# A change to a kernel

A Trainium2 kernel in raw Bass. Each change is traced through the code before it is run; then its result is given, and at the end why.

## The inputs

From the reference program:

~~~python
D_MODEL = 1024
BATCH = 1
SEQ = 256
DEPTH = 1
CHUNK = 64
D_CONV = D_MODEL
CONV_WIDTH = 31
D_SGU = D_MODEL
SGU_BLOCK = 128
SGU_GROUPS = 8
SGU_GROUP_DIM = D_SGU // SGU_GROUPS
D_IN = 2 * D_CONV + 2 * D_SGU + 2 * D_MODEL
SPLITS = (D_CONV, 2 * D_CONV, 2 * D_CONV + 2 * D_SGU, 2 * D_CONV + 2 * D_SGU + D_MODEL)
N_EXPERTS = 32
TOP_K = 4
D_EXPERT = D_MODEL
SWIGLU_LIMIT = 7.0
SWIGLU_ALPHA = 1.702
MOE_BLOCK = 128
LN_EPS = 1e-5
DEEPNORM_ALPHA = float((2 * DEPTH) ** 0.25)
DEEPNORM_BETA = float((8 * DEPTH) ** -0.25)
DEPTH_2 = 2
N_MIXERS = 2
N_POOL_LAYERS = (DEPTH_2 + 1) // 2
N_GDN_LAYERS = DEPTH_2 // 2
PLE_DIM = 256
D_FF = 4 * D_MODEL
POOL_WINDOWS = (2, 4, 8, 16)
N_POOL_GROUPS = len(POOL_WINDOWS)
POOL_GROUP = D_MODEL // N_POOL_GROUPS
GDN_HEADS = 8
GDN_HEAD_DIM = 128
GDN_KEY_DIM = GDN_HEADS * GDN_HEAD_DIM
GDN_VAL_DIM = GDN_HEADS * GDN_HEAD_DIM
GDN_CONV_DIM = 2 * GDN_KEY_DIM + GDN_VAL_DIM
CONV_WIDTH_2 = 4
RMS_EPS = 1e-6
L2_EPS = 1e-6
def setup_inputs(seed=0):
    out = dict(first_inputs(seed))
    for name, value in second_inputs(seed + 1).items():
        if name != "x":
            out[name + "_2"] = value
    return out
def setup_inputs(seed=0):
    import zlib
    import numpy as np
    out = dict(_drawn_inputs(seed))
    spreads = {}
    factors = {'b_mod': 4.473,
     'b_in': 8.0,
     'conv_b': 8.0,
     'ln_a_g': 8.0,
     'ln_a_b': 33.121,
     'b_a': 23.851,
     'ln_v_g': 8.0,
     'ln_v_b': 38.342,
     'b_s': 7.676,
     'b_b': 25.721,
     'b_out': 8.0,
     'b_router': 22.125,
     'b_gu': 8.0,
     'b_dn': 8.0,
     'post2_b': 3.048,
     'pool_b_2': 4.198,
     'gdn_norm_w_2': 25.824,
     'ple_gate_b_2': 8.0}
    for name, (base, spread) in spreads.items():
        noise = np.random.default_rng([zlib.crc32(name.encode()), seed]).standard_normal(out[name].shape)
        drawn = base * np.exp(spread * noise) if base else spread * noise
        out[name] = __import__('jax').numpy.asarray(drawn.astype(out[name].dtype))
    for name, factor in factors.items():
        out[name] = (out[name] * factor).astype(out[name].dtype)
    return out
~~~

## The kernel

This version passes the check below. Parts that the changes do not touch are left out, as marked.

~~~python
from contextlib import ExitStack
# ... lines 2 to 7 stand in the diff
ACT = mybir.ActivationFunctionType
AX = mybir.AxisListType
P = 128
BANKS = 8
# ... lines 12 to 17 stand in the diff
PE_OVER = ("gathered", "gate", "up", "spread_T", "act_T0", "act_T1", "down", "scattered")
DVE_MAIN = ("gate_min", "next_slots0", "next_slots1", "spread0", "spread1", "gated", "up_clip", "act0", "act1",
            "next_tokens", "next_row", "act_T0", "act_T1")
# ... lines 21 to 23 left out
def build(nc, A, out):
    S, D = A["x"].shape[1], A["x"].shape[2]
    NT = S // P
    ND = D // P
    NH = D // BANK
    TAPS = A["conv_w"].shape[1]
    PADC = TAPS - 1
    NE = A["w_router"].shape[2]
# ... lines 32 to 35 left out
    ALPHA2 = 4.0 ** 0.25
    LIMIT, SWIGLU = 7.0, 1.702
    WINDOWS = (2, 4, 8, 16)
    HEADS = A["gdn_a_log_2"].shape[1]
    DFF = A["mlp_w1_2"].shape[2]
    GTAPS = A["gdn_conv_2"].shape[1]
    NBLK = S // BLK
    assert NT == 2 and D == 1024 and HEADS == ND and NG == ND and NE == 32
    ctx = ExitStack()
    with ctx:
        def sb(name, shape, dt=F32):
# ... lines 47 to 54 stand in the diff
        cols = sb("cols", [P, BANK])
        ident = sb("ident", [P, P])
        ones = sb("ones", [P, P])
        minus_half = sb("minus_half", [P, 8])
        before = sb("before", [P, P])
# ... lines 60 to 85 left out
        sm = sb("sm", [P, 16, NT, HEADS])
        alog_bc = sb("alog_bc", [P, HEADS])
        dt_bc = sb("dt_bc", [P, HEADS])
        normw_bc = sb("normw_bc", [P, P])
        w_ba = sb("w_ba", [P, ND, 2 * HEADS])
        banks = [ctx.enter_context(nc.psum_tensor(f"bank{i}", [P, BANK], F32)) for i in range(BANKS)]
        def a(i, w=1):
            return area[:, i * 2048:(i + w) * 2048]
        def feat(i):
            return a(i).rearrange("p (m t) -> p m t", t=S)
        def tok(i):
# ... lines 97 to 103 stand in the diff
            return [unit(w, kq, c) for c0 in cs for kq in range(2) for c in range(c0, c0 + 4)]
        def slabs(w, cs):
            return [unit(w, kq, c) for c in cs for kq in range(w.shape[0] // (UK * P))]
        w_mod, w_in = A["w_mod"][0], A["w_in"][0]
        gdn_in, gdn_out = A["gdn_w_in_2"][0], A["gdn_w_out_2"][0]
        C = D // BANK
        stream = []
        def add(name, units):
            stream.extend((name, u) for u in units)
        add("mod1", fours(w_mod, (0,)))
        add("a_gate", slabs(w_in, range(C, 2 * C)))
# ... lines 115 to 123 left out
        PRE = len(stream)
        assert PRE % RING == 0
        for i in range(2):
            if i == 1:
                add("qkv", slabs(gdn_in, range(0, 3 * C)))
                add("z", slabs(gdn_in, range(3 * C, 4 * C)))
                add("gdn_out", slabs(gdn_out, range(C)))
            add(f"gate{i}", slabs(A["ple_gate_w_2"][i], range(C)))
            add(f"w1_{i}", slabs(A["mlp_w1_2"][i], range(DFF // BANK)))
            add(f"w2_{i}", [unit(A["mlp_w2_2"][i], kq, c) for kq in range(DFF // (UK * P)) for c in range(C)])
        first_unit = {}
        for n, (name, _) in enumerate(stream):
            first_unit.setdefault(name, n)
        EXPERT = [("gu", kq, c) for pair in (0, 2) for kq in range(2) for c in (pair, pair + 1)] + \
                 [("dn", kq, c) for kq in range(2) for c in range(2)]
# ... lines 139 to 148 stand in the diff
                total[0] += 1
            first_group[name] = total[0]
            total[0] += n
# ... lines 152 to 194 left out
        def G(name, i=0):
            return first_group[name] + i
        def bank(g):
            return banks[g % BANKS]
        used, at = {}, [0] * BANKS
# ... lines 200 to 214 left out
        def claim(pe, g):
            if used[g] > 1:
                pe.wait_ge(bank_free[g % BANKS], used[g] - 1)
        def full(eng, g):
            eng.wait_ge(bank_full[g % BANKS], used[g])
        def emptied(eng, g):
            eng.wait_ge(bank_free[g % BANKS], used[g])
        def fills(ins, g):
            ins.then_inc(bank_full[g % BANKS], 1)
        def empties(ins, g):
# ... lines 225 to 230 stand in the diff
        ws_in = sem("ws_in")
        rows_in = sem("rows_in")
        bc_in = sem("bc_in")
# ... lines 234 to 243 left out
        hid_ready = sem("hid_ready")
# ... lines 245 to 310 left out
        class Steps:
            def __init__(self, sem_, main, over, base):
                self.sem, self.base, self.over_len = sem_, base, len(over)
                self.per = len(main) + (NBLK - 1) * len(over)
                self.main = {n: (NBLK - 1) * len(over) + i + 1 for i, n in enumerate(main)}
                self.over = {n: i + 1 for i, n in enumerate(over)}
            def did(self, eng, where, step):
                e, b = where
                if isinstance(b, int):
                    eng.wait_ge(self.sem, e * self.per + (self.base + self.main[step]))
                else:
                    eng.wait_ge(self.sem, e * self.per + b * self.over_len +
                                (self.base - self.over_len + self.over[step]))
            def started(self, eng, where):
                e, b = where
                if isinstance(b, int):
                    eng.wait_ge(self.sem, e * self.per + (self.base + (NBLK - 1) * self.over_len))
                else:
                    eng.wait_ge(self.sem, e * self.per + b * self.over_len + (self.base - self.over_len))
# ... lines 330 to 332 left out
        def experts(eng, steps, overflow, last_block):
            with eng.Fori(0, NE) as e:
                n_tok = eng.value_load(counts[0:1, bass.ds(e, 1)], min_val=0, max_val=S)
                with eng.Fori(1, NBLK) as b:
                    with eng.If(n_tok - b * BLK > 0):
                        overflow((e, b))
                    with eng.Else():
                        steps.started(eng, (e, b))
                        eng.sem_inc(steps.sem, steps.over_len)
                last_block((e, 0))
        block = ctx.enter_context(nc.Block())
        @block.sync
# ... lines 345 to 352 stand in the diff
                    sp.wait_ge(w_used, n - RING + 1)
                sp.dma_start(ring[:, s, :, :], stream[n][1]).then_inc(w_full[s], 16)
            def expert_source(u, e):
                kind, kq, c = EXPERT[u]
                w = A["w_gu"] if kind == "gu" else A["w_dn"]
                w = w[0, bass.ds(e, 1), :, :] if not isinstance(e, int) else w[0, e:e + 1, :, :]
                return w[:, UK * P * kq:UK * P * (kq + 1), BANK * c:BANK * (c + 1)]\
                    .rearrange("o (k p) n -> p (o k) n", p=P)
            for n in range(PRE):
                load(n)
            for u in range(NU):
                if u < RING:
                    sp.wait_ge(w_used, PRE - RING + u + 1)
                elif u == RING:
                    sp.wait_ge(areas_free, 1)
                sp.dma_start(eslot[u], expert_source(u, 0)).then_inc(w_full[u], 16)
            with sp.Fori(1, NE) as e:
                for u in range(NU):
                    sp.wait_ge(w_used, e * NU + (PRE - NU + u + 1))
                    sp.dma_start(eslot[u], expert_source(u, e)).then_inc(w_full[u], 16)
            for n in range(PRE, len(stream)):
                load(n)
            sp.wait_ge(x_ready, 5)
            sp.dma_start(out[0].rearrange("(t p) d -> p t d", p=P), x_tok).then_inc(out_done, 16)
            sp.wait_ge(out_done, 16)
        @block.gpsimd
        def _(pool):
            n = [0]
            def link(ins):
                n[0] += 1
                ins.then_inc(pool_step, 1)
                pool.wait_ge(pool_step, n[0])
# ... lines 385 to 393 left out
            def inverse_root(t):
                roots[0] += 1
                pool.wait_ge(root_asked, roots[0])
                nc.gpsimd.tensor_tensor(t, t, minus_half[:, 0:t.shape[1]], ALU.pow).then_inc(root_given, 1)
# ... lines 398 to 438 left out
            late = [0]
            def load(*pairs):
                for dst, src in pairs:
                    late[0] += 16
                    pool.dma_start(dst, src).then_inc(late_in, 16)
                pool.wait_ge(late_in, late[0])
# ... lines 445 to 489 left out
        def _(pe):
            mm = nc.tensor.matmul
            owed = [False]
            def settle(ins):
                if owed[0]:
                    ins.then_inc(w_used, 1)
                    owed[0] = False
# ... lines 497 to 505 left out
            def unit_ready(n):
                pe.wait_ge(w_full[slot_of(n)], landed_count(n))
                return ring[:, slot_of(n), :, :]
            def feature_major(name, gname, xT, n_slab):
                n0 = first_unit[name]
                for s in range(n_slab):
                    u = [unit_ready(n0 + 2 * s), unit_ready(n0 + 2 * s + 1)]
                    for q in range(2):
                        g = G(gname, 2 * s + q)
                        claim(pe, g)
                        for m in range(2):
                            for k in range(ND):
                                c = (2 * q + m) * P
                                ins = mm(bank(g)[:, m * S:(m + 1) * S], u[k // UK][:, k % UK, c:c + P],
                                         xT[:, k, :], start=k == 0, stop=k == ND - 1)
                                settle(ins)
                                if q == 1 and m == 1 and k == UK - 1:
                                    ins.then_inc(w_used, 1)
                        fills(ins, g)
                    owed[0] = True
            def token_major(name, gname, lhs, n_slab, bias=None):
                n0 = first_unit[name]
                for s in range(n_slab):
                    u = [unit_ready(n0 + 2 * s), unit_ready(n0 + 2 * s + 1)]
                    for t in range(NT):
                        g = G(gname, NT * s + t)
                        claim(pe, g)
                        if bias is not None:
                            mm(bank(g)[:, :], ones[0:1, :], bias[0:1, BANK * s:BANK * (s + 1)],
                               start=True, stop=False)
                        for k in range(ND):
                            ins = mm(bank(g)[:, :], lhs(k, t), u[k // UK][:, k % UK, :],
                                     start=k == 0 and bias is None, stop=k == ND - 1)
                            settle(ins)
                            if t == NT - 1 and k == UK - 1:
# ... lines 541 to 546 stand in the diff
                for q in range(4):
                    transposed(G(gname, q), [(src[:, t, (2 * q + m) * P:(2 * q + m + 1) * P], m * S + t * P)
                                             for m in range(2) for t in range(NT)])
            def to_tokens(gname, src, wait=None):
                for hf in range(NH):
                    for t in range(NT):
                        if wait:
                            wait(hf)
                        transposed(G(gname, NT * hf + t),
                                   [(src[:, 4 * hf + m, t * P:(t + 1) * P], m * P) for m in range(4)])
# ... lines 557 to 569 left out
            def modulation(name, rounds):
                for r in range(rounds):
                    g = G(name, r)
                    claim(pe, g)
                    for kq in range(2):
                        n0 = first_unit[name] + 8 * r + 4 * kq
                        u = [unit_ready(n0 + j) for j in range(4)]
                        for k in range(UK):
                            for j in range(4):
# ... lines 579 to 581 left out
                                if k == UK - 1 and not (kq == 1 and j == 3):
                                    ins.then_inc(w_used, 1)
# ... lines 584 to 628 left out
            to_tokens("y_tok", feat(7), wait=lambda hf: (emptied(pe, G("w_out", 2 * hf)),
# ... lines 630 to 677 left out
            def gate_or_up(e, bk, u0, part, x, last):
# ... lines 679 to 682 left out
                for kt in range(ND):
                    for hf in range(2):
# ... lines 685 to 691 left out
                        elif kt % UK == UK - 1 and last:
                            ins.then_inc(w_used, 1)
            def weights(e, u):
                pe.wait_ge(w_full[u], e * 16 + (16 * (PRE // RING if u < RING else 0) + 16))
# ... lines 696 to 707 left out
            def down(w, last):
                for n, kt in enumerate((0, 1, 4, 5, 2, 3, 6, 7)):
                    if n % 4 == 0:
                        DV.did(pe, w, f"act_T{n // 4}")
                    for hf in range(2):
# ... lines 713 to 718 left out
                        if kt in (3, 7) and last:
                            ins.then_inc(w_used, 1)
# ... lines 721 to 746 left out
            def last_block(w):
# ... lines 748 to 751 left out
                scatter(spread_T, y_blk).then_inc(w_used, 1)
                gate_or_up(e, bU, 4, 1, xg, True)
                DV.did(pe, w, "next_slots1")
                gather(slots).then_inc(w_used, 1)
# ... lines 756 to 761 left out
            pe.wait_ge(moe_act, AC.base + NE * AC.per)
# ... lines 763 to 783 left out
            for gi in range(4):
                g = G("pool", gi)
                claim(pe, g)
                for m in range(2):
                    for k in range(2):
                        ins = mm(bank(g)[:, m * S:(m + 1) * S], pw[:, gi, k, m * P:(m + 1) * P],
                                 pooled[:, 2 * gi + k, :], start=k == 0, stop=k == 1)
                fills(ins, g)
            for gi in range(4):
                emptied(pe, G("pool", gi))
            to_tokens("pool_tok", feat(7))
            def ffn(i):
                pe.wait_ge(x_ready, 2 + 2 * i)
                to_features(f"xT_{i}", x_tok)
                pe.wait_ge(late_in, 192 + 48 * i)
                pt = area[:, 8 * 2048:8 * 2048 + 512].rearrange("p (t c) -> p t c", t=NT)
                transposed(G(f"pT_{i}"), [(pt[:, t, m * P:(m + 1) * P], m * S + t * P)
# ... lines 801 to 809 stand in the diff
                for s in range(NH):
                    for t in range(NT):
                        g = G(f"proj_{i}", NT * s + t)
                        claim(pe, g)
                        for k in range(2):
# ... lines 815 to 837 stand in the diff
                                ins.then_inc(w_used, 1)
                        if kq == KQ - 1:
                            owed[0] = True
            ffn(0)
            pe.wait_ge(x_ready, 3)
# ... lines 843 to 868 stand in the diff
            ev = [0]
            def dve_step_ready():
                ev[0] += 1
                pe.wait_ge(gdn_dve, ev[0])
            def heads(name, fn, qs=(0, 1), at=0, ready=None):
                for q in qs:
                    g = G(name, at + q)
                    if ready:
                        ready(q)
                    claim(pe, g)
# ... lines 879 to 890 left out
            for n in range(NT):
# ... lines 892 to 932 left out
                for c in range(2):
# ... lines 934 to 940 left out
                    def o_of(bk, i, h):
                        if not first:
                            mm(bk[r, i * P:(i + 1) * P], H["qdT"][:, h, r], H["state"][:, h, :],
                               start=True, stop=False)
                        return mm(bk[r, i * P:(i + 1) * P], H["qkT"][r, h, r], H["u"][r, h, :],
                                  start=first, stop=True)
                    if 2 * n + c < 3:
                        heads(f"S.{n}.{c}", lambda bk, i, h: mm(
                            bk[:, i * P:(i + 1) * P], kd[r, h, :], H["u"][r, h, :], start=True, stop=True))
                    heads(f"o.{n}.{c}", o_of)
                dve_step_ready()
# ... lines 952 to 959 stand in the diff
            f = nc.scalar.activation
            n = [0]
            def link(ins):
                n[0] += 1
                ins.then_inc(act_step, 1)
                act.wait_ge(act_step, n[0])
            def load(dst, src, s):
                act.dma_start(dst, src).then_inc(s, 16)
# ... lines 968 to 1035 left out
            def act_block(w, st, y):
# ... lines 1037 to 1039 left out
                f(st, banks[4][:, 0:S], ACT.Copy).then_inc(moe_act, 1)
                if isinstance(w[1], int):
                    act.wait_ge(w_used, w[0] * NU + (PRE + NU))
                else:
                    PE.did(act, w, "down")
# ... lines 1045 to 1077 stand in the diff
            act.wait_ge(cpad_ready, 1)
# ... lines 1079 to 1085 stand in the diff
                    g = G(f"qkv{s}", q)
                    full(act, g)
                    empties(f(cp[:, s % 2, 2 * q:2 * q + 2, 3:3 + S],
# ... lines 1089 to 1100 stand in the diff
            link(f(s_["ea"][:, 0, :], alog_bc[:, :], ACT.Exp))
            f(s_["sp"], s_["abs"], ACT.Ln, bias=1.0).then_inc(gdn_act, 1)
            ev = [2]
# ... lines 1104 to 1106 left out
            def copy_heads(name, dst):
                for q in range(2):
                    g = G(name, q)
                    full(act, g)
                    empties(f(dst[:, 4 * q:4 * q + 4, :],
                              bank(g)[:, :].rearrange("p (h d) -> p h d", d=P), ACT.Copy), g)
            for n_ in range(NT):
# ... lines 1114 to 1122 left out
                copy_heads(f"qT.{n_}", H["qT"])
                copy_heads(f"kbT.{n_}", H["kbT"])
                copy_heads(f"X1.{n_}", H["X"])
                for s in range(1, 6):
                    copy_heads(f"T{s}.{n_}", H["T"])
                copy_heads(f"u.{n_}", H["u"])
                copy_heads(f"wT.{n_}", H["wT"])
                for c in range(2):
                    r = slice(c * KCH, (c + 1) * KCH)
                    for q in range(2):
                        g = G(f"o.{n_}.{c}", q)
# ... lines 1134 to 1140 stand in the diff
            v = nc.vector
            n = [0]
            def link(ins):
                n[0] += 1
                ins.then_inc(dve_step, 1)
                dve.wait_ge(dve_step, n[0])
# ... lines 1147 to 1249 left out
            for nm, i in (("w_b", 7), ("w_a", 6)):
                for q in range(4):
# ... lines 1252 to 1262 left out
                    if nm == "w_a":
                        emptied(dve, g)
                        emptied(dve, G("w_b", q))
                        v.tensor_tensor(feat(6)[:, 2 * q:2 * q + 2, :], feat(6)[:, 2 * q:2 * q + 2, :],
                                        feat(7)[:, 2 * q:2 * q + 2, :], ALU.add).then_inc(m_ready, 1)
            dve.wait_ge(m_ready, 4)
            for q in range(4):
                g = G("w_out", q)
                full(dve, g)
                for m in range(2):
                    mi = 2 * q + m
                    ins = v.tensor_scalar(feat(7)[:, mi, :], bank(g)[:, m * S:(m + 1) * S], col("b_out", mi),
                                          modc[:, 16 + mi:17 + mi], ALU.add, ALU.mult)
# ... lines 1276 to 1283 stand in the diff
                        xs = x_tok[:, t, hf * BANK:(hf + 1) * BANK]
                        empties(v.scalar_tensor_tensor(xs, xs, alpha, bank(g)[:, :], ALU.mult, ALU.add), g)
                for i in range(4):
                    emptied(dve, G(gname, i))
            residual("y_tok", ALPHA1)
            layer_norm(x_tok, lambda: tick(bc_used))
            moments(x_tok)
            for t in range(NT):
                link(normalised(tok(3), x_tok, t))
# ... lines 1293 to 1295 left out
            for r in range(3):
                ps = slice(NE * r, NE * (r + 1))
                for hf in range(2):
                    cs = slice(hf * 1024, (hf + 1) * 1024)
# ... lines 1300 to 1377 left out
            def gated_and_up(w):
# ... lines 1379 to 1383 left out
                for i in range(2):
                    cs = slice(i * 256, (i + 1) * 256)
# ... lines 1386 to 1430 left out
            for t in range(NT):
                for hf in range(NH):
                    g = G("moe", 2 * t + hf)
                    full(dve, g)
                    cs = slice(hf * BANK, (hf + 1) * BANK)
# ... lines 1436 to 1443 left out
            W = PADC + S
# ... lines 1445 to 1450 left out
            for gi, w in enumerate(WINDOWS):
# ... lines 1452 to 1461 left out
                xs = apad[:, m0:m0 + 2, PADC:W]
# ... lines 1463 to 1470 left out
            for gi in range(4):
                g = G("pool", gi)
                full(dve, g)
                for m in range(2):
                    mi = 2 * gi + m
                    ins = v.tensor_scalar(feat(7)[:, mi, :], bank(g)[:, m * S:(m + 1) * S], col("pool_b", mi),
                                          col("pool_scale", mi), ALU.add, ALU.mult)
                    if m == 0:
                        link(ins)
                empties(ins, g)
# ... lines 1481 to 1486 stand in the diff
                        emptied(dve, G(f"gate_{i}", NT * s + t))
                        g = G(f"proj_{i}", NT * s + t)
# ... lines 1489 to 1498 stand in the diff
                        g = G(f"w2_{i}", NT * s + t)
                        full(dve, g)
                        cs = slice(s * BANK, (s + 1) * BANK)
                        empties(v.tensor_tensor(pe_part[:, t, cs], bank(g)[:, :], pe_part[:, t, cs], ALU.add), g)
                        emptied(dve, g)
                        link(v.scalar_tensor_tensor(x_tok[:, t, cs], x_tok[:, t, cs], ALPHA2, pe_part[:, t, cs],
# ... lines 1505 to 1510 stand in the diff
            def qkv_tokens(s):
                for t in range(NT):
                    g = G(f"qkvT{s}", t)
                    full(dve, g)
# ... lines 1515 to 1520 stand in the diff
                    emptied(dve, G(f"qkv{s}", q))
                for j in range(GTAPS):
                    for m in range(4):
                        w = col("gdn_conv", j * 3 * ND + 4 * s + m)
                        src, dst = cp[:, s % 2, m, j:j + S], sl[s % 2][:, m, :]
                        if j == 0:
                            ins = v.tensor_scalar(dst, src, w, None, ALU.mult)
                        else:
                            ins = v.scalar_tensor_tensor(dst, src, w, dst, ALU.mult, ALU.add)
# ... lines 1530 to 1537 stand in the diff
            link(v.tensor_copy(s_["b"], ba[:, :, 0:HEADS]))
            empties(v.tensor_tensor(s_["al"], ba[:, :, HEADS:2 * HEADS],
                                    dt_bc[:, :].unsqueeze(1).to_broadcast([P, NT, HEADS]), ALU.add), g)
# ... lines 1541 to 1548 left out
            link(v.scalar_tensor_tensor(s_["sp"], s_["al"], 0.0, s_["sp"], ALU.max, ALU.add))
# ... lines 1550 to 1560 left out
            for n_ in range(NT):
# ... lines 1562 to 1617 left out
                link(v.tensor_tensor(H["XT"], ident[:, :].unsqueeze(1).to_broadcast([P, HEADS, P]), H["M"],
                                     ALU.subtract))
# ... lines 1620 to 1622 left out
                for s in range(1, 6):
                    if s < 5:
                        for q in range(2):
# ... lines 1626 to 1631 stand in the diff
                        for i, dst in todo:
                            g = G(f"XX{s}.{n_}", i)
                            full(dve, g)
                            d4 = dst[:, 4 * q:4 * q + 4, :]
                            empties(v.tensor_tensor(d4, d4, bank(g)[:, :].rearrange("p (h d) -> p h d", d=P),
                                                    ALU.subtract), g)
                            emptied(dve, g)
                tick(gdn_dve)
                for c in range(2):
                    r = slice(c * KCH, (c + 1) * KCH)
# ... lines 1642 to 1678 left out
                link(v.tensor_tensor(H["o"], H["o"], normw_bc[:, :].unsqueeze(1).to_broadcast([P, HEADS, P]),
                                     ALU.mult))
                for i in range(NT * NH):
# ... lines 1682 to 1691 stand in the diff
    import numpy as np
    import concourse.bacc as bacc
    from concourse.bass_utils import run_bass_kernel_spmd
    nc = bacc.Bacc("TRN2", target_bir_lowering=False, num_devices=1)
    arrays, A = {}, {}
    for name, value in inputs.items():
        array = np.ascontiguousarray(value)
        arrays[f"in_{name}"] = array
        A[name] = nc.dram_tensor(f"in_{name}", array.shape, mybir.dt.from_np(array.dtype), kind="ExternalInput").ap()
    out = nc.dram_tensor("out", inputs["x"].shape, F32, kind="ExternalOutput").ap()
# ... lines 1702 to 1704 left out
~~~

## The check

Each version is built for the chip and then run in the instruction-level simulator with its race detector on. The run must end, and the outputs must be finite and agree with the reference within bounds. A version can fail by a data race, a semaphore race, a deadlock, NaN or inf, wrong values, a read of memory that it has not written, or a refusal by the build. The simulator fills memory that was never written with NaN and refuses most reads of bytes that still belong to an earlier tile.

## Change 1, to the kernel above

~~~diff
--- before.py
+++ after.py
@@ -2,6 +2,7 @@
 import concourse.bass as bass
 from concourse import mybir
 F32 = mybir.dt.float32
+F32R = mybir.dt.float32r
 BF16 = mybir.dt.bfloat16
 I32 = mybir.dt.int32
 ALU = mybir.AluOpType
@@ -12,6 +13,8 @@
 BANK = 512
 UK = 4
 RING = 10
+RING2 = 4
+SPLITS = 3
 KCH = 64
 BLK = 64
 PE_MAIN = ("gate", "scattered", "up", "next_gathered", "act_T0", "act_T1", "spread_T")
@@ -47,8 +50,12 @@
             return ctx.enter_context(nc.sbuf_tensor(name, shape, dt))
         def sem(name):
             return ctx.enter_context(nc.semaphore(name))
+        ring_base = -(-nc.sbuf_base // 32) * 32
         ring = sb("ring", [P, RING, UK, BANK])
+        ring_r = nc.alloc_sbuf_tensor_at("ring_r", [P, RING, UK, BANK], F32R, offset=ring_base)
+        area_base = -(-nc.sbuf_base // 32) * 32
         area = sb("area", [P, 11 * 2048])
+        area_r = nc.alloc_sbuf_tensor_at("area_r", [P, 11 * 2048], F32R, offset=area_base)
         apad = sb("apad", [P, ND, PADC + S])
         gain_bc = sb("gain_bc", [P, D])
         bias_bc = sb("bias_bc", [P, D])
@@ -97,7 +104,14 @@
             return a(i).rearrange("p (t d) -> p t d", d=D)
         def half(i, j):
             return area[:, i * 2048 + j * 1024:i * 2048 + (j + 1) * 1024].rearrange("p (h d) -> p h d", d=P)
+        def feat_r(i):
+            return area_r[:, i * 2048:(i + 1) * 2048].rearrange("p (m t) -> p m t", t=S)
+        def tok_r(i):
+            return area_r[:, i * 2048:(i + 1) * 2048].rearrange("p (t d) -> p t d", d=D)
         x_tok = tok(0)
+        X_HIGH, X_LOW = 1, 9
+        HID = 2
+        HID_HIGH = (10, 7, 8, X_HIGH)
         def unit(w, kq, c):
             return w[UK * P * kq:UK * P * (kq + 1), BANK * c:BANK * (c + 1)].rearrange("(k p) n -> p k n", p=P)
         def fours(w, cs):
@@ -139,10 +153,32 @@
         NU = len(EXPERT)
         extra = [a(9).rearrange("p (k n) -> p k n", n=BANK), a(10).rearrange("p (k n) -> p k n", n=BANK)]
         eslot = [ring[:, u, :, :] if u < RING else extra[u - RING] for u in range(NU)]
+        LATE = {name: n - PRE for name, n in first_unit.items() if n >= PRE}
         def slot_of(n):
-            return (n if n < PRE else n - PRE) % RING
+            return n % RING if n < PRE else (n - PRE) % RING2
         def landed_count(n):
-            return 16 * (n // RING + 1) if n < PRE else 16 * (PRE // RING + NE + (n - PRE) // RING + 1)
+            return 16 * (n // RING + 1) if n < PRE else 16 * (PRE // RING + NE + (n - PRE) // RING2 + 1)
+        def unit_high(i):
+            return ring_r[:, RING2 + 2 * (i % SPLITS), :, :]
+        def unit_low(i):
+            return ring_r[:, RING2 + 2 * (i % SPLITS) + 1, :, :]
+        assert RING2 + 2 * SPLITS == RING
+        def split_unit(eng, i, part):
+            raw = ring[:, i % RING2, :, :]
+            if part == "high":
+                eng.wait_ge(w_full[i % RING2], landed_count(PRE + i))
+                eng.wait_ge(w_used, PRE + NU * NE + max(i - SPLITS + 1, 0))
+                nc.scalar.activation(unit_high(i), raw, ACT.Copy).then_inc(w_high, 1)
+            else:
+                eng.wait_ge(w_high, i + 1)
+                nc.vector.tensor_tensor(unit_low(i), raw, unit_high(i), ALU.subtract).then_inc(w_split, 1)
+        class Splitter:
+            def __init__(self, eng, part):
+                self.eng, self.part, self.next = eng, part, 0
+            def below(self, end):
+                for i in range(self.next, min(end, len(stream) - PRE)):
+                    split_unit(self.eng, i, self.part)
+                self.next = max(self.next, end)
         first_group, total = {}, [0]
         def group(name, n, align=None):
             while align is not None and total[0] % BANKS != align:
@@ -225,6 +261,9 @@
             ins.then_inc(bank_free[g % BANKS], 1)
         w_full = [sem(f"w_full{u}") for u in range(NU)]
         w_used = sem("w_used")
+        w_high, w_split = sem("w_high"), sem("w_split")
+        x_high = sem("x_high")
+        hid_high = sem("hid_high")
         root_asked, root_given = sem("root_asked"), sem("root_given")
         x_in = sem("x_in")
         packs_in = sem("packs_in")
@@ -345,8 +384,8 @@
         def _(sp):
             def load(n):
                 s = slot_of(n)
-                if n >= PRE + RING:
-                    sp.wait_ge(w_used, NU * NE + n - RING + 1)
+                if n >= PRE + RING2:
+                    sp.wait_ge(w_split, n - PRE - RING2 + 1)
                 elif n >= PRE:
                     sp.wait_ge(w_used, PRE + NU * (NE - 1) + (n - PRE) + 1)
                 elif n >= RING:
@@ -541,6 +580,60 @@
                                 ins.then_inc(w_used, 1)
                         fills(ins, g)
                     owed[0] = True
+            def late_unit(i):
+                pe.wait_ge(w_split, i + 1)
+                return unit_high(i), unit_low(i)
+            def three(out_, a_, b_, start, stop):
+                ins = mm(out_, a_[0], b_[0], start=start, stop=False)
+                settle(ins)
+                mm(out_, a_[0], b_[1], start=False, stop=False)
+                return mm(out_, a_[1], b_[0], start=False, stop=stop)
+            def parts_of(xs, *at):
+                return tuple(x[(slice(None),) + at] for x in xs)
+            def feature_major_late(name, gname, xs, slab, gi):
+                gs = [G(gname, gi), G(gname, gi + 1)]
+                for h in range(2):
+                    i = LATE[name] + 2 * slab + h
+                    u = late_unit(i)
+                    for q in range(2):
+                        if h == 0:
+                            claim(pe, gs[q])
+                        for m in range(2):
+                            c = (2 * q + m) * P
+                            for k in range(UK):
+                                ins = three(bank(gs[q])[:, m * S:(m + 1) * S],
+                                            parts_of(u, k, slice(c, c + P)),
+                                            parts_of(xs, UK * h + k, slice(None)),
+                                            h == 0 and m == 0 and k == 0, h == 1 and m == 1 and k == UK - 1)
+                        if h == 1:
+                            fills(ins, gs[q])
+                    if h == 0:
+                        ins.then_inc(w_used, 1)
+                    else:
+                        owed[0] = True
+            def token_major_late(name, gname, lhs, n_slab, bias=None):
+                for s in range(n_slab):
+                    for h in range(2):
+                        u = late_unit(LATE[name] + 2 * s + h)
+                        for t in range(NT):
+                            g = G(gname, NT * s + t)
+                            if h == 0:
+                                claim(pe, g)
+                                if bias is not None:
+                                    mm(bank(g)[:, :], ones[0:1, :], bias[0:1, BANK * s:BANK * (s + 1)],
+                                       start=True, stop=False)
+                            for k in range(UK):
+                                ins = three(bank(g)[:, :], lhs(UK * h + k, t),
+                                            parts_of(u, k, slice(None)),
+                                            h == 0 and k == 0 and bias is None, h == 1 and k == UK - 1)
+                            if h == 1:
+                                fills(ins, g)
+                        if h == 0:
+                            ins.then_inc(w_used, 1)
+                    owed[0] = True
+            xs = (feat_r(X_HIGH), feat_r(X_LOW))
+            def x_parts(k, t):
+                return parts_of(xs, k, slice(t * P, (t + 1) * P))
             def tokens_of(xT):
                 return lambda k, t: xT[:, k, t * P:(t + 1) * P]
             def to_features(gname, src, first=True):
@@ -801,9 +894,8 @@
                                           for m in range(2) for t in range(NT)])
                 for q in range(4):
                     emptied(pe, G(f"xT_{i}", q))
-                xT = feat(1)
                 gb = area[0:1, 8 * 2048 + 1024:9 * 2048]
-                token_major(f"gate{i}", f"gate_{i}", tokens_of(xT), C, bias=gb)
+                token_major_late(f"gate{i}", f"gate_{i}", x_parts, C, bias=gb)
                 emptied(pe, G(f"pT_{i}"))
                 pT = area[:, 8 * 2048 + 512:8 * 2048 + 1024].rearrange("p (m t) -> p m t", m=2)
                 proj = tok(7)
@@ -815,23 +907,24 @@
                             ins = mm(bank(g)[:, :], pT[:, k, t * P:(t + 1) * P],
                                      proj[:, k, s * BANK:(s + 1) * BANK], start=k == 0, stop=k == 1)
                         fills(ins, g)
-                feature_major(f"w1_{i}", f"w1_{i}", xT, DFF // BANK)
-                n0 = first_unit[f"w2_{i}"]
+                for s in range(DFF // BANK):
+                    feature_major_late(f"w1_{i}", f"w1_{i}", xs, s, 2 * s)
+                n0 = LATE[f"w2_{i}"]
                 KQ = DFF // (UK * P)
                 for j in range(4):
                     claim(pe, G(f"w2_{i}", j))
                 for kq in range(KQ):
                     pe.wait_ge(hid_ready, 2 * (DFF // BANK * i + kq + 1))
                     for c in range(C):
-                        u = unit_ready(n0 + C * kq + c)
+                        u = late_unit(n0 + C * kq + c)
                         for t in range(NT):
                             g = G(f"w2_{i}", NT * c + t)
                             for k in range(UK):
                                 f = UK * kq + k
-                                hid = feat(2 + f // 8)[:, f % 8, t * P:(t + 1) * P]
-                                ins = mm(bank(g)[:, :], hid, u[:, k, :], start=kq == 0 and k == 0,
-                                         stop=kq == KQ - 1 and k == UK - 1)
-                                settle(ins)
+                                hid = parts_of((feat_r(HID_HIGH[f // 8]), feat_r(HID + f // 8)),
+                                               f % 8, slice(t * P, (t + 1) * P))
+                                ins = three(bank(g)[:, :], hid, parts_of(u, k, slice(None)),
+                                            kq == 0 and k == 0, kq == KQ - 1 and k == UK - 1)
                             if kq == KQ - 1:
                                 fills(ins, g)
                             elif t == NT - 1:
@@ -843,26 +936,26 @@
             to_features("x4T", x_tok)
             for q in range(4):
                 emptied(pe, G("x4T", q))
-            xT = feat(1)
             sl = [half(6, j).rearrange("p (m u) d -> p m (u d)", m=4) for j in range(2)]
             def qkv_T(s):
                 pe.wait_ge(silu_ready, s + 1)
                 for t in range(NT):
                     transposed(G(f"qkvT{s}", t), [(sl[s % 2][:, m, t * P:(t + 1) * P], m * P) for m in range(4)])
-            n0 = first_unit["qkv"]
             for s in range(6):
-                first_unit[f"qkv{s}"] = n0 + 2 * s
-                feature_major(f"qkv{s}", f"qkv{s}", xT, 1)
+                feature_major_late("qkv", f"qkv{s}", xs, s, 0)
                 if s:
                     qkv_T(s - 1)
-            token_major("z", "z", tokens_of(xT), C)
+            token_major_late("z", "z", x_parts, C)
             g = G("ba")
             claim(pe, g)
             pe.wait_ge(late_in, 144)
             for t in range(NT):
                 for k in range(ND):
-                    ins = mm(bank(g)[:, t * 2 * HEADS:(t + 1) * 2 * HEADS], xT[:, k, t * P:(t + 1) * P],
-                             w_ba[:, k, :], start=k == 0, stop=k == ND - 1)
+                    for i in (X_HIGH, X_LOW):
+                        ins = mm(bank(g)[:, t * 2 * HEADS:(t + 1) * 2 * HEADS],
+                                 feat(i)[:, k, t * P:(t + 1) * P], w_ba[:, k, :],
+                                 start=k == 0 and i == X_HIGH, stop=k == ND - 1 and i == X_LOW)
+                        settle(ins)
             fills(ins, g)
             qkv_T(5)
             kk, qq = tok(3), tok(2)
@@ -952,8 +1045,8 @@
                 heads(f"oT.{n}", tr(lambda h: H["o"][:, h, :]))
             for n in range(NT):
                 both_emptied(f"oT.{n}")
-            oT = tok(2)
-            token_major("gdn_out", "gdn_out", lambda k, t: oT[:, t, k * P:(k + 1) * P], C)
+            oT = (tok_r(2), tok_r(3))
+            token_major_late("gdn_out", "gdn_out", lambda k, t: parts_of(oT, t, slice(k * P, (k + 1) * P)), C)
             ffn(1)
         @block.scalar
         def _(act):
@@ -1045,33 +1138,54 @@
                 f(y, banks[7][:, :], ACT.Copy).then_inc(moe_act, 1)
             act.wait_ge(route_ready, 3)
             experts(act, AC, lambda w: act_block(w, spread_T_o, y_blk_o), lambda w: act_block(w, spread_T, y_blk))
+            late = Splitter(act, "high")
+            late.below(2)
             for q in range(4):
                 g = G("x2T", q)
                 full(act, g)
                 empties(f(apad[:, 2 * q:2 * q + 2, PADC:PADC + S],
                           bank(g)[:, :].rearrange("p (m t) -> p m t", m=2), ACT.Copy), g)
-            def copy_T(gname, dst):
+            def copy_high(gname):
                 for q in range(4):
                     g = G(gname, q)
                     full(act, g)
-                    empties(f(dst[:, 2 * q:2 * q + 2, :], bank(g)[:, :].rearrange("p (m t) -> p m t", m=2),
-                              ACT.Copy), g)
+                    f(feat_r(X_HIGH)[:, 2 * q:2 * q + 2, :], bank(g)[:, :].rearrange("p (m t) -> p m t", m=2),
+                      ACT.Copy).then_inc(x_high, 1)
             def ffn(i):
-                copy_T(f"xT_{i}", feat(1))
+                w0 = LATE[f"gate{i}"]
+                late.below(w0 + 2)
+                copy_high(f"xT_{i}")
                 g = G(f"pT_{i}")
                 full(act, g)
                 empties(f(area[:, 8 * 2048 + 512:8 * 2048 + 1024], bank(g)[:, :], ACT.Copy), g)
                 for s in range(NH):
+                    late.below(w0 + 2 * s + 4)
                     for t in range(NT):
                         g = G(f"gate_{i}", NT * s + t)
                         full(act, g)
                         empties(f(tok(6)[:, t, s * BANK:(s + 1) * BANK], bank(g)[:, :], ACT.Sigmoid), g)
-                for q in range(2 * DFF // BANK):
+                w0 = LATE[f"w1_{i}"]
+                def square_high(q):
+                    c = HID_HIGH[q // 4] * 2048 + q % 4 * BANK
+                    emptied(act, G(f"w1_{i}", q))
+                    f(area_r[:, c:c + BANK], area[:, HID * 2048 + q * BANK:HID * 2048 + (q + 1) * BANK],
+                      ACT.Square).then_inc(hid_high, 1)
+                NQ = 2 * DFF // BANK
+                for q in range(NQ):
+                    if q % 2 == 0:
+                        late.below(w0 + q + 4)
                     g = G(f"w1_{i}", q)
                     full(act, g)
-                    empties(f(area[:, 2 * 2048 + q * BANK:2 * 2048 + (q + 1) * BANK], bank(g)[:, :], ACT.Relu), g)
+                    empties(f(area[:, HID * 2048 + q * BANK:HID * 2048 + (q + 1) * BANK], bank(g)[:, :],
+                              ACT.Relu), g)
+                    if q < NQ - 4:
+                        square_high(q)
+                late.below(w0 + NQ + 2)
+                for q in range(NQ - 4, NQ):
+                    square_high(q)
+                late.below(w0 + 2 * NQ + 2)
             ffn(0)
-            copy_T("x4T", feat(1))
+            copy_high("x4T")
             cp = apad[:, :, :].rearrange("p m t -> p (m t)")[:, 0:8 * (S + 3)]\
                 .rearrange("p (c m t) -> p c m t", c=2, m=4)
             sl = [half(6, j).rearrange("p (m u) d -> p m (u d)", m=4) for j in range(2)]
@@ -1079,7 +1193,9 @@
             def silu(s):
                 act.wait_ge(conv4_ready, s + 1)
                 f(sl[s % 2], sl[s % 2], ACT.Silu).then_inc(silu_ready, 1)
+            w0 = LATE["qkv"]
             for s in range(6):
+                late.below(w0 + 2 * s + 4)
                 if s >= 2:
                     act.wait_ge(conv4_ready, s - 1)
                 for q in range(2):
@@ -1089,12 +1205,15 @@
                               bank(g)[:, :].rearrange("p (m t) -> p m t", m=2), ACT.Copy), g)
                 if s:
                     silu(s - 1)
+                late.below(w0 + 2 * s + 5)
             silu(5)
             for s in range(NH):
+                late.below(w0 + 2 * s + 16)
                 for t in range(NT):
                     g = G("z", NT * s + t)
                     full(act, g)
                     empties(f(tok(5)[:, t, s * BANK:(s + 1) * BANK], bank(g)[:, :], ACT.Silu), g)
+            late.below(w0 + 19)
             act.wait_ge(gdn_act, 1)
             link(f(s_["beta"], s_["b"], ACT.Sigmoid))
             link(f(s_["abs"], s_["abs"], ACT.Exp, scale=-1.0))
@@ -1134,7 +1253,11 @@
                         full(act, g)
                         empties(f(H["o"][r, 4 * q:4 * q + 4, :],
                                   bank(g)[r, :].rearrange("p (h d) -> p h d", d=P), ACT.Copy), g)
-                copy_heads(f"oT.{n_}", tok(2)[:, n_, :].rearrange("p (h d) -> p h d", d=P))
+                for q in range(2):
+                    g = G(f"oT.{n_}", q)
+                    full(act, g)
+                    f(tok_r(2)[:, n_, q * BANK:(q + 1) * BANK], bank(g)[:, :], ACT.Copy).then_inc(x_high, 1)
+            late.below(w0 + 20)
             ffn(1)
         @block.vector
         def _(dve):
@@ -1276,8 +1399,20 @@
                     if m == 0:
                         link(ins)
                 empties(ins, g)
-            def residual(gname, alpha):
+            late = Splitter(dve, "low")
+            highs = [0]
+            def low_part(g, dst, high):
+                highs[0] += 1
+                dve.wait_ge(x_high, highs[0])
+                full(dve, g)
+                empties(v.tensor_tensor(dst, bank(g)[:, :].rearrange("p (m t) -> p m t", m=dst.shape[1])
+                                        if len(dst.shape) == 3 else bank(g)[:, :], high, ALU.subtract), g)
+            def x_low(gname):
+                for q in range(4):
+                    low_part(G(gname, q), feat_r(X_LOW)[:, 2 * q:2 * q + 2, :], feat_r(X_HIGH)[:, 2 * q:2 * q + 2, :])
+            def residual(gname, alpha, between=lambda hf: None):
                 for hf in range(NH):
+                    between(hf)
                     for t in range(NT):
                         g = G(gname, NT * hf + t)
                         full(dve, g)
@@ -1481,6 +1616,10 @@
             residual("pool_tok", ALPHA2)
             layer_norm(x_tok, lambda: (tick(x_ready), tick(bc_used)))
             def ffn(i):
+                w0 = LATE[f"gate{i}"]
+                late.below(w0 + 1)
+                x_low(f"xT_{i}")
+                late.below(w0 + 6)
                 pe_part = tok(6)
                 for s in range(NH):
                     for t in range(NT):
@@ -1489,10 +1628,21 @@
                         full(dve, g)
                         cs = slice(s * BANK, (s + 1) * BANK)
                         empties(v.tensor_tensor(pe_part[:, t, cs], bank(g)[:, :], pe_part[:, t, cs], ALU.mult), g)
-                for q in range(2 * DFF // BANK):
+                w0 = LATE[f"w1_{i}"]
+                NQ = 2 * DFF // BANK
+                for q in range(NQ):
+                    if q < NQ - 4 and q % 2 == 0:
+                        late.below(w0 + q + 4)
+                    elif q >= NQ - 4 and q % 2 == 0:
+                        late.below(w0 + q + 6)
                     emptied(dve, G(f"w1_{i}", q))
-                    h = area[:, 2 * 2048 + q * BANK:2 * 2048 + (q + 1) * BANK]
-                    v.tensor_tensor(h, h, h, ALU.mult).then_inc(hid_ready, 1)
+                    dve.wait_ge(hid_high, NQ * i + q + 1)
+                    c = slice(HID * 2048 + q * BANK, HID * 2048 + (q + 1) * BANK)
+                    ch = HID_HIGH[q // 4] * 2048 + q % 4 * BANK
+                    link(v.tensor_tensor(area[:, c], area[:, c], area[:, c], ALU.mult))
+                    v.tensor_tensor(area_r[:, c], area[:, c], area_r[:, ch:ch + BANK], ALU.subtract)\
+                        .then_inc(hid_ready, 1)
+                late.below(w0 + 2 * NQ + 2)
                 for s in range(NH):
                     for t in range(NT):
                         emptied(dve, G(f"proj_{i}", NT * s + t))
@@ -1505,6 +1655,8 @@
                                                     ALU.mult, ALU.add))
                 layer_norm(x_tok, lambda: (tick(x_ready), tick(bc_used)))
             ffn(0)
+            w0 = LATE["qkv"]
+            x_low("x4T")
             cp = apad[:, :, :].rearrange("p m t -> p (m t)")[:, 0:8 * (S + 3)]\
                 .rearrange("p (c m t) -> p c m t", c=2, m=4)
             sl = [half(6, j).rearrange("p (m u) d -> p m (u d)", m=4) for j in range(2)]
@@ -1515,6 +1667,7 @@
                     dst = tok(2 + s // 2)[:, t, (s % 2) * BANK:(s % 2 + 1) * BANK]
                     empties(v.tensor_copy(dst, bank(g)[:, :]), g)
             for s in range(6):
+                late.below(w0 + 2 * s + 4)
                 if s >= 2:
                     qkv_tokens(s - 2)
                 for q in range(2):
@@ -1530,8 +1683,11 @@
                         n[0] += 1
                         ins.then_inc(dve_step, 1)
                     dve.wait_ge(dve_step, n[0])
+                    if j == 1:
+                        late.below(w0 + 2 * s + 5)
                 tick(conv4_ready)
             qkv_tokens(4)
+            late.below(w0 + 16)
             g = G("ba")
             full(dve, g)
             ba = bank(g)[:, 0:4 * HEADS].rearrange("p (t c) -> p t c", t=NT)
@@ -1626,6 +1782,8 @@
                             full(dve, G(f"T{s}.{n_}", q))
                         link(v.tensor_tensor(H["M"], H["AT"], masked_by(s + 1), ALU.mult))
                         tick(gdn_dve)
+                        if n_ == 1 and s < 4:
+                            late.below(w0 + 16 + s)
                     for q in range(2):
                         todo = [(2 * q, H["X"]), (2 * q + 1, H["XT"])] if s < 5 else [(q, H["XT"])]
                         full(dve, G(f"XX{s}.{n_}", todo[-1][0]))
@@ -1682,10 +1840,10 @@
                     emptied(dve, G("z", i))
                 link(v.tensor_tensor(H["o"], H["o"], by_head(zz, n_), ALU.mult))
                 tick(gdn_dve)
-                if n_ == 0:
-                    for q in range(2):
-                        full(dve, G("oT.0", q))
-            residual("gdn_out", ALPHA2)
+                for q in range(2):
+                    cs = slice(q * BANK, (q + 1) * BANK)
+                    low_part(G(f"oT.{n_}", q), tok_r(3)[:, n_, cs], tok_r(2)[:, n_, cs])
+            residual("gdn_out", ALPHA2, between=lambda hf: late.below(w0 + 20 + 2 * hf))
             layer_norm(x_tok, lambda: (tick(x_ready), tick(bc_used)))
             ffn(1)
 def kernel(**inputs):
~~~

### Trace

1. Hunks in order.
 - Constants: F32R, RING2=4, SPLITS=3.
 - Aliases `ring_r`, `area_r` over `ring`, `area`; X_HIGH=1, X_LOW=9, HID_HIGH=(10,7,8,1).
 - Late units: raw slots 0-3, high slots 4/6/8, low slots 5/7/9; `split_unit`, `Splitter`.
 - Semaphores w_high, w_split, x_high, hid_high; sync loads now wait on w_split.
 - TensorE: `three`, `feature_major_late`, `token_major_late`; `ba` sums two parts.
 - ScalarE: `copy_high`, `square_high`, `late.below` calls.
 - VectorE: `low_part`, hidden low parts, `late.below` calls, `oT` low part in tok 3.

2. Unit numbers. With D=1024 and DFF=4096: gate0 0-3, w1_0 4-19, w2_0 20-35, qkv 36-47, z 48-51, gdn_out 52-55, gate1 56-59, w1_1 60-75, w2_1 76-91; total 92. `below` clips at `len(stream) - PRE`, so the last request of 94 is harmless.

3. Aliases. `ring_base` rounds up `nc.sbuf_base` just before `sb("ring", ...)`, and the area pair repeats this. The F32R names therefore cover the same bytes. Operands named through `_r` are written through `_r`: `unit_high` by ScalarE, `unit_low` by VectorE, X parts and hidden parts likewise. How the allocator treats an explicit offset is not printed.

4. Raw slots. Unit 0 waits `PRE + NU*(NE-1) + 1`, which is slot 0's last expert use. Unit 4 waits w_split>=1, and unit 91 waits w_split>=88, i.e. unit 87 split. VectorE's low waits w_high i+1, so both readers of the raw slot are done. `landed_count` for unit 5 is 16*(PRE//RING+NE+2): slot 1's second late load. This agrees.

5. High/low slots. Unit 0 waits w_used >= PRE+NU*NE, so experts have left slots 4-9. Unit 3 waits for one late use (unit 0, same slot); unit 55 waits 53, which includes unit 52. VectorE overwrites the low slot only after w_high, so it inherits that wait. TensorE waits w_split i+1. The Trainium skill's TensorE page says matmuls complete in program order, so `settle` on a later matmul covers earlier reads. No race remains here.

6. Can the in-order engines deadlock in ffn(0)? ScalarE does highs 0,1, then copies xT. VectorE does low 0, x_low, then asks lows 1-5. ScalarE does high 2; high 3 needs unit 0 used, whose low is done. Gate s=0 needs low 1, available. High 4 needs unit 1, settled by unit 2's first matmul; high 5 needs unit 2. Neither needs VectorE beyond low 2. Then high 6 needs unit 3, settled by w1's first matmul with low 4 done; proj does not wait for high 6. High 7 needs unit 4.

7. Middle and end of w1_0. At q=2 ScalarE wants highs 8,9, needing units 5,6 used; VectorE at q=0 made lows 6,7. At q=14 it wants 20,21, needing 18 and 19 uses, so unit 18 must run; VectorE at q=12 requests below 22 and makes lows 18,19 before 20,21, while ScalarE made 18,19 at q=12. VectorE at q=14 wants lows 22,23. High 22 needs unit 19 settled by w2's unit 20, whose low is ready and whose `hid_ready` of 2 is met. The chain moves.

8. w2 and x4T. ScalarE requests below 38. High 37 needs 35 uses: unit 34 is `owed` and settled by unit 35. High 38 is requested only after `copy_high("x4T")`, and the first x4T transpose settles unit 35. No cycle.

9. qkv. s=0: highs 38,39 need 36,37 uses, the last reached in unit 36. High 40 comes after the copies and needs unit 37 settled by unit 38. At s=1 `silu(0)` precedes high 42; that high needs the first transpose of `qkv_T(0)`, which waits for the silu, and the silu is already issued. VectorE's low 42 sits after j==1 of conv 1, with conv 0 already ticked. s=5: high 50 needs the first transpose of `qkv_T(4)`; `silu(4)` comes before it and low 48 was made at s=4. `silu(5)` follows and conv 5 can finish. Closed by `late.below(w0 + 2 * s + 5)` standing after `silu(s - 1)`.

10. z to gate1. Highs 52,53 need units 49,50; low 50 is from conv 5. z tile 2 needs low 51, requested after `qkv_tokens(4)`. High 54 needs unit 51, settled by `settle(ins)` in `ba`. Lows 52-54 come at n_=1, s=1..3. High 55 needs unit 52, requested after oT.1; low 55 is `between(0)`, before any wait on gdn_out. Lows 56,57 at `between(1)` need units 53,54 used, not unit 55. High 58 needs unit 55, settled by the first xT_1 transpose; ScalarE has already passed xT_1 and pT. The chain closes.

11. Are accumulation bits damaged by two m halves and two h passes? `start` is set only at h==0, m==0, k==0. The Trainium skill's PSUM page says the first flag clears the bank's bits, and a later unflagged write onto a clear bit overwrites. Thus m=1 first overwrites, then adds. A second start at m=1 would have hurt h=1; it is absent. In `ba` the start for t=1 follows the completed t=0 sum, so it only clears bits no longer needed.

12. Buffer reuse. HID_HIGH[1], [2] hit proj and pT in areas 7, 8 at q=4..11: `full(act, g)` for w1 follows those TensorE reads. HID_HIGH[3] is X_HIGH: squares 12-15 come after the loop that waited for w1 group 15, so X_HIGH reads are finished. Each square waits `emptied` for its own Relu; VectorE waits hid_high, then `link`s the product before subtracting. TensorE waits hid_ready. Counts per layer are 16 and match `NQ * i + q + 1`.

13. Does the pool engine load ffn(1)'s inputs into areas 7/8 while w2_0 still reads HID_HIGH there? The lines holding those waits are left out, as is the placement of the H tiles; this stays open and is not counted as a fault.

14. X parts. `copy_high` no longer frees the bank, but `low_part` waits x_high and full, then frees it, so one release per group remains. The x_high order is xT_0, x4T, oT.0, oT.1, xT_1 on both sides. X_HIGH/X_LOW are read through `ba`; VectorE's GDN work starts after `full` on `ba`, and ScalarE's after gdn_act.

15. oT low in tok 3 destroys kk row n_. TensorE's oT.n transposes come after all chunk matmuls of that n, and VectorE waits full on oT.n; its own kk reads precede. Row 1 is untouched at n_=0. The removed `full` on oT.0 is subsumed.

16. Values. high+low covers raw; only low×low is dropped. Square on ScalarE need not equal the VectorE product, because low is formed as product minus the stored high. `ba` uses both parts in F32. Precision should hold.

17. Weighing: no certain fault was found. The riskiest new access is the square into X_HIGH, closed by placing `for q in range(NQ - 4, NQ): square_high(q)` after the `full` of w1 group 15. Remaining doubts are unprinted pool waits and the builder's treatment of the aliases. The forecast is a pass.

Verdict before the run: it passes the check (chance of passing: 77 in 100).

### Result

The version read memory that it had not written, or went out of bounds.

~~~text
RuntimeError: Attempt to read data for sbuf tensor area (id: 8) accessed memory that's potentially conflicting with
  - area_r_50 (line 58, 
~~~

## Trying a fix

The message, cut after "line 58", says that a read through `area` (id 8) met bytes that conflict with `area_r_50`; line 58 of the failing file allocates `area_r`. The overlap itself is likely not the objection, because ordinary `area` reads come much earlier. `copy_high` and `low_part` write X_HIGH and X_LOW through `feat_r`, and the changed `ba` loop then reads both as `feat(i)`, the one printed read that crosses names. Raw units, Relu results and products are read under the name that wrote them. `w_ba` is F32, so renaming only the other operand would mix dtypes. A repair must give `ba` an F32 operand written through `area`. Area 10 is free once w2_0 is done, and VectorE can copy the x4T banks there before freeing them.

~~~diff
--- before.py
+++ after.py
@@ -952,9 +952,8 @@
             for t in range(NT):
                 for k in range(ND):
-                    for i in (X_HIGH, X_LOW):
-                        ins = mm(bank(g)[:, t * 2 * HEADS:(t + 1) * 2 * HEADS],
-                                 feat(i)[:, k, t * P:(t + 1) * P], w_ba[:, k, :],
-                                 start=k == 0 and i == X_HIGH, stop=k == ND - 1 and i == X_LOW)
-                        settle(ins)
+                    ins = mm(bank(g)[:, t * 2 * HEADS:(t + 1) * 2 * HEADS],
+                             feat(HID_HIGH[0])[:, k, t * P:(t + 1) * P], w_ba[:, k, :],
+                             start=k == 0, stop=k == ND - 1)
+                    settle(ins)
             fills(ins, g)
             qkv_T(5)
@@ -1657,4 +1656,10 @@
             ffn(0)
             w0 = LATE["qkv"]
+            for q in range(4):
+                g = G("x4T", q)
+                dve.wait_ge(x_high, highs[0] + q + 1)
+                full(dve, g)
+                link(v.tensor_copy(feat(HID_HIGH[0])[:, 2 * q:2 * q + 2, :],
+                                   bank(g)[:, :].rearrange("p (m t) -> p m t", m=2)))
             x_low("x4T")
             cp = apad[:, :, :].rearrange("p m t -> p (m t)")[:, 0:8 * (S + 3)]\
~~~

`ba` now reads F32 bytes written through `area`. Each copy waits for `x_high` and its bank, and `link` finishes it before `low_part` frees the bank, for which TensorE waits. `settle` still releases unit 51, and no new wait closes a cycle. The new risk is area 10: a left-out line might write it before `full` on `ba`, or a left-out GDN read might cross names too. Both look less likely than a pass. Chance of passing: 66 in 100.

The patched version passed the check.

The run confirms that `ba` may read an F32 copy written through `area`; the patched version was not run on a chip. The patch removes the mixed pair of names that the check refuses; by the printed code the bytes read before were already in place and in order, so it only quiets the check. It gives up the two-part sum in `ba` and adds four linked VectorE copies. "A repair must give `ba` an F32 operand written through `area`" is too strict: an operand read under `area_r` would meet the rule too. "Area 10 is free" guessed at left-out lines.

## Why change 1 failed

The deciding rule is that most reads, a plain matmul's operand here among them, have to use the name under which their bytes were last written; it is read from the message and from the check's refusal of most reads of bytes that belong to another tile. Before the change `copy_T` wrote `feat(1)` and `ba` read `feat(1)`, so one name served both. The order was already sound, and both names give the same address. By the code only the checker objects; no chip run is shown.

The trace in hindsight. Step 3 stopped short. It said "Operands named through `_r` are written through `_r`" and tested only that direction. The reverse, an operand named through `area` whose bytes were last written through `area_r`, was never asked. Step 14 passed over the place with "X_HIGH/X_LOW are read through `ba`", and step 16 used it for precision only, without quoting `feat(i)`. The printed code had it all: `feat` returns a view of `area`, while the other late matmuls on X take `xs = (feat_r(X_HIGH), feat_r(X_LOW))`, so `ba` stands out.

Step 17 left "the builder's treatment of the aliases" as a doubt, though the check as stated already refuses most reads of bytes that still belong to an earlier tile. That was reason to go through the reads under each name. Its forecast of a pass was false, and so was its choice of the square into X_HIGH as the riskiest new access: the read in `ba` was.

To carry over. When a change lays a second tensor name over existing bytes, list every read through the old name and check that the last write of those bytes used that name too, since this simulator refuses the mixed pair in most reads even when the order is right.
